# A change to a kernel

A Trainium2 kernel in Tile. Each change is traced through the code before it is run; then its result is given, and at the end why.

## The inputs

From the reference program:

~~~python
D_MODEL = 2048
BATCH = 1
SEQ = 256
DEPTH = 2
CHUNK = 64
Q_BLOCK = 128
N_A = DEPTH // 2
N_B = DEPTH - N_A
PLE_DIM = 256
RMS_EPS = 1e-6
NEG_INF = -1e30
SB_HEAD_DIM = 128
SB_HEADS = D_MODEL // SB_HEAD_DIM
SB_WIDTH = SB_HEADS * SB_HEAD_DIM
QK_NOPE_DIM = 128
QK_ROPE_DIM = 64
V_HEAD_DIM = 128
MLA_HEADS = D_MODEL // V_HEAD_DIM
Q_LORA_RANK = D_MODEL // 4
KV_LORA_RANK = D_MODEL // 4
MLA_WIDTH = MLA_HEADS * V_HEAD_DIM
QK_HEAD_DIM = QK_NOPE_DIM + QK_ROPE_DIM
ROPE_THETA = 10000.0
DEPTH_2 = 1
N_META = 16
MIX_WIDTH = D_MODEL
GLA_WIDTH = MIX_WIDTH // 2
POOL_WIDTH = MIX_WIDTH - GLA_WIDTH
GLA_HEADS = 4
GLA_DV = GLA_WIDTH // GLA_HEADS
GLA_DK = GLA_DV // 2
GLA_KW = GLA_HEADS * GLA_DK
GATE_RANK = 16
GATE_TAU = 16.0
POOL_WINDOWS = (2, 4, 8, 16)
POOL_GROUPS = len(POOL_WINDOWS)
POOL_GC = POOL_WIDTH // POOL_GROUPS
D_FF = 4 * D_MODEL
EPS = 1e-6
D_IN = 2 * GLA_KW + 2 * GLA_WIDTH + GATE_RANK + POOL_WIDTH
_drawn_inputs = setup_inputs
def setup_inputs(seed=0):
    out = dict(first_inputs(seed))
    for name, value in second_inputs(seed + 1).items():
        if name != "x":
            out[name + "_2"] = value
    return out
def setup_inputs(seed=0):
    import zlib
    import numpy as np
    out = dict(_drawn_inputs(seed))
    spreads = {}
    factors = {'norm1_w_2': 5.315,
     'gate_b_2': 6.104,
     'gla_norm_w_2': 8.0,
     'norm2_w_2': 14.298,
     'final_norm_w_2': 7.708,
     'pool_scale_2': 3.217}
    for name, (base, spread) in spreads.items():
        noise = np.random.default_rng([zlib.crc32(name.encode()), seed]).standard_normal(out[name].shape)
        drawn = base * np.exp(spread * noise) if base else spread * noise
        out[name] = __import__('jax').numpy.asarray(drawn.astype(out[name].dtype))
    for name, factor in factors.items():
        out[name] = (out[name] * factor).astype(out[name].dtype)
    return out
~~~

## The kernel

This version passes the check below. Parts that the changes do not touch are left out, as marked.

~~~python
from collections import deque
from contextlib import ExitStack
import numpy as np
import concourse.bass as bass
import concourse.tile as tile
from concourse import mybir
from concourse._compat import with_exitstack
F32 = mybir.dt.float32
F32R = mybir.dt.float32r
U32 = mybir.dt.uint32
AF = mybir.ActivationFunctionType
ALU = mybir.AluOpType
AX = mybir.AxisListType
PSUM = bass.MemoryType.PSUM
P = 128
T = 256
D = 2048
NC = D // P
H = 16
META = 16
T2 = T + META
CH = 64
EPS = 1e-6
NEG = -1e30
WB = 5
RB = 4
LAG = 3
G_PRE0, G_POST0, G_KV, G_PRE1, G_POST1, G_N1, G_N2, G_FW = (16 * i for i in range(8))
G_KVL, G_QL, G_GN, G_PS, G_GB, G_ME, G_MO, G_EPS = 128, 132, 136, 138, 146, 150, 151, 152
NG = 154
C_ID, C_TRI, C_STR, C_GLA, C_ONE, C_COS, C_SIN = 0, 128, 256, 384, 512, 640, 896
NCONST = 1152
GATES_A = {13: (), 14: (), 15: (13, 14, 15)}
BLOCKS_C = [("cl", 0)]
for _h in range(4):
    BLOCKS_C += [("ck", _h), ("cqq", _h), ("cv", 2 * _h), ("cv", 2 * _h + 1), ("cr", 2 * _h), ("cr", 2 * _h + 1)]
BLOCKS_C += [("cp", _n) for _n in range(8)]
GATES_B = (1, 3, 4, 6, 8, 10, 12, 16)
def halves(blocks):
    o = [(name, n, k) for k in range(2) for name, n in blocks[:4]]
    return o + [(name, n, k) for name, n in blocks[4:] for k in range(2)]
def plan():
    o = []
    for g in range(4):
        o += [("av", g, t) for t in range(8)]
        for h in range(4 * g, 4 * g + 4):
            o += [("aq", h, 0), ("aq", h, 1), ("ak", h, 0), ("ak", h, 1)]
            for n in GATES_A.get(h, (h,)):
                o += [("ag", n, 0), ("ag", n, 1)]
    def residual(wo, pp, pg):
        r = halves([(wo, n) for n in range(16)])
        r += [(pp, t, 0) for t in range(4)]
        r += [(pg, n, k) for k in range(2) for n in range(2)]
        r += [(pg, n, k) for n in range(2, 16) for k in range(2)]
        return r
    o += residual("oa", "pp0", "pg0")
    o += halves([("dkv", n) for n in range(5)] + [("cq", n) for n in range(4)])
    o += [("uv", g, t) for g in range(2) for t in range(2)]
    for j in range(8):
        if j in (4, 6):
            o += [("uv", j // 2, 0), ("uv", j // 2, 1)]
        o += [("uq", j, 0), ("uk", j, 0)]
        if j % 2 == 0:
            o += [("ur", j // 2, 0)]
        o += [("bg", n, k) for n in range(GATES_B[j - 1] if j else 0, GATES_B[j]) for k in range(2)]
    o += residual("ob", "pp1", "pg1")
    o += halves(BLOCKS_C)
    o += halves([("oc", n) for n in range(16)])
    for g in range(4):
        o += [("m1", 16 * g + n, k) for n in range(16) for k in range(2)]
        o += [("m2", 16 * g + n, k) for n in range(16) for k in range(2)]
    return o
class Kernel:
    def __init__(self, ctx, tc, wstream):
        self.tc, self.nc = tc, tc.nc
        self.wstream = wstream
        self.plan = plan()
        self.n_dma = self.n_split = self.n_taken = self.n_done = 0
        self.low = None
        self.raw, self.tiles, self.held = {}, {}, set()
        self.ng = 0
        self.slots = {}
        self.bg = deque()
        self.wpool = ctx.enter_context(tc.tile_pool(name="w", bufs=1))
        self.main = ctx.enter_context(tc.tile_pool(name="main", bufs=1))
        self.ps = ctx.enter_context(tc.tile_pool(name="ps", bufs=1, space=PSUM))
        self.x = self.main.tile([P, NC, T], F32, tag="x", name="x")
    def load(self):
        r = self.wpool.tile([P, 1024], F32, tag="raw", name="raw", bufs=RB)
        self.nc.sync.dma_start(out=r, in_=self.wstream[self.n_dma])
        self.raw[self.n_dma] = r
        self.n_dma += 1
    def split(self):
        nc = self.nc
        if self.low is not None:
            lo, r, hi = self.low
            nc.vector.tensor_tensor(out=lo, in0=r, in1=hi.bitcast(F32), op=ALU.subtract)
            self.low = None
        elif self.n_split < min(len(self.plan), self.n_done + WB - 1):
            i = self.n_split
            while self.n_dma < min(len(self.plan), i + RB):
                self.load()
            r = self.raw.pop(i)
            hi = self.wpool.tile([P, 1024], F32R, tag="whi", name="whi", bufs=WB)
            lo = self.wpool.tile([P, 1024], F32R, tag="wlo", name="wlo", bufs=WB)
            nc.scalar.activation(out=hi, in_=r, func=AF.Copy)
            self.tiles[i] = (hi, lo)
            self.low = (lo, r, hi)
            self.n_split += 1
    def take(self, *key):
        i = self.n_taken
        assert self.plan[i] == key, (self.plan[i], key)
        self.n_taken += 1
        while i not in self.tiles or (i == self.n_split - 1 and self.low):
            self.split()
        return self.tiles.pop(i)
    def done(self, n=1):
        self.n_done += n
    def add(self, gen):
        self.bg.append([0, gen])
    def step(self):
        for _ in range(len(self.bg)):
            task = self.bg.popleft()
            if task[0] > 0:
                task[0] -= 1
                self.bg.append(task)
                continue
            try:
                task[0] = (next(task[1]) or 1) - 1
                self.bg.append(task)
            except StopIteration:
                pass
    def tick(self):
        if self.low is None:
            self.split()
            self.step()
        else:
            self.step()
            self.split()
    def until(self, ready):
        while not ready():
            self.step()
    def drain(self):
        while self.bg:
            task = self.bg.popleft()
            if next(task[1], self) is not self:
                self.bg.append(task)
    def psum(self, tag, bufs=1):
        return self.ps.tile([P, 512], F32, tag=tag, name=tag, bufs=bufs)
    def bank(self, tag):
        while tag in self.held:
            yield 1
        self.held.add(tag)
        return self.psum(tag)
    def free(self, tag):
        self.held.discard(tag)
    def slot(self, tag, bufs):
        while self.slots.get(tag, 0) >= bufs:
            yield 1
        self.slots[tag] = self.slots.get(tag, 0) + 1
    def unslot(self, *tags):
        for tag in tags:
            self.slots[tag] -= 1
    def gps(self, n=1):
        self.until(lambda: self.ng + n <= 4)
        self.ng += n
        return self.psum("g", 4)
    def gfree(self, n=1):
        self.ng -= n
    def copy(self, out, in_, scale=1.0):
        self.nc.scalar.activation(out=out, in_=in_, func=AF.Copy, scale=scale)
    def tt(self, out, a, b, op):
        self.nc.vector.tensor_tensor(out=out, in0=a, in1=b, op=op)
    def stt(self, out, a, s, b, op0, op1):
        self.nc.vector.scalar_tensor_tensor(out=out, in0=a, scalar=s, in1=b, op0=op0, op1=op1)
    def ev_sum(self, pool, ps, out, scale=1.0):
        t = pool.tile([P, T], F32, tag="ev", name="ev", bufs=3)
        self.copy(t, ps[:, 0:T], scale)
        yield 1
        if scale == 1.0:
            self.tt(out, ps[:, T : 2 * T], t, ALU.add)
        else:
            self.stt(out, ps[:, T : 2 * T], scale, t, ALU.mult, ALU.add)
        self.gfree()
    def high(self, hi, src, gain=1.0):
        self.copy(hi, src, gain)
    def low_part(self, lo, hi, src, gain=None):
        if gain is None:
            self.tt(lo, src, hi.bitcast(F32), ALU.subtract)
        else:
            self.stt(lo, src, gain, hi.bitcast(F32), ALU.mult, ALU.subtract)
    def pair(self, xp, src, gain=None):
        self.high(xp[:, 0], src, 1.0 if gain is None else gain)
        self.low_part(xp[:, 1], xp[:, 0], src, gain)
    def mm(self, ps, lhsT, rhs, start, stop):
        self.nc.tensor.matmul(ps, lhsT, rhs, start=start, stop=stop)
    def half_ws(self, ps, w, chunks, ktot, xp, rows=slice(0, T), w0=0):
        hi, lo = w
        for kk, c in enumerate(chunks):
            s = slice(w0 + kk * P, w0 + (kk + 1) * P)
            self.mm(ps[:, 0 : 2 * T], hi[:, s], xp[:, c, :, rows], c == 0, False)
            self.mm(ps[:, T : 2 * T], lo[:, s], xp[:, c, 0, rows], False, c == ktot - 1)
    def half_ws3(self, ps, w, chunks, ktot, xp, rows, w0=0):
        hi, lo = w
        for kk, c in enumerate(chunks):
            s = slice(w0 + kk * P, w0 + (kk + 1) * P)
            self.mm(ps, hi[:, s], xp[:, c, 0, rows], c == 0, False)
            self.mm(ps, hi[:, s], xp[:, c, 1, rows], False, False)
            self.mm(ps, lo[:, s], xp[:, c, 0, rows], False, c == ktot - 1)
    def half(self, ps, name, n, h, xp, rows, evac):
        w = self.take(name, n, h)
        for q in range(2):
            chunks = range(8 * h + 4 * q, 8 * h + 4 * q + 4)
            if rows is None:
                self.half_ws(ps, w, chunks, NC, xp, w0=512 * q)
            else:
                ps = ps[:, : rows.stop - rows.start]
                self.half_ws3(ps, w, chunks, NC, xp, rows, w0=512 * q)
            if q == 1:
                self.done()
                if h == 1:
                    self.add(evac(ps))
            self.tick()
    def block(self, name, n, xp, evac, rows=None):
        ps = self.gps()
        for h in range(2):
            self.half(ps, name, n, h, xp, rows, evac)
    def blocks(self, items, mid=None):
        pss = [self.gps() for _ in items[:4]]
        for h in range(2):
            if h == 1 and mid is not None:
                mid()
            for (name, n, xp, evac, rows), ps in zip(items, pss):
                self.half(ps, name, n, h, xp, rows, evac)
        for item in items[4:]:
            self.block(*item)
    def accumulate(self, pool, acc, src, first, engine=None):
        if first:
            self.nc.scalar.activation(out=acc, in_=src, func=AF.Square)
            yield 1
        else:
            sq = pool.tile([P, T], F32, tag="sq", name="sq", bufs=2)
            self.nc.scalar.activation(out=sq, in_=src, func=AF.Square)
            yield 1
            (engine or self.nc.vector).tensor_tensor(out=acc, in0=acc, in1=sq, op=ALU.add)
    def rstd(self, pool, out, ssq, inv_n):
        n = out.shape[-1]
        nc = self.nc
        v = pool.tile([P, T2], F32, tag="rv", name="rv", bufs=1)[:, :n]
        a = pool.tile([P, T2], F32, tag="rva", name="rva", bufs=1)[:, :n]
        nc.vector.tensor_scalar(out=v, in0=ssq, scalar1=inv_n, scalar2=EPS, op0=ALU.mult, op1=ALU.add)
        nc.scalar.activation(out=a, in_=v, func=AF.Ln)
        nc.scalar.activation(out=out, in_=a, func=AF.Exp, scale=-0.5)
        yield 1
        self.stt(a, out, -0.5, out, ALU.mult, ALU.mult)
        self.tt(a, a, v, ALU.mult)
        self.stt(out, a, 1.5, out, ALU.add, ALU.mult)
    def norm(self, pool, acc, inv_n, store, wait=2):
        n = acc.shape[-1]
        yield wait
        ps = yield from self.bank("m")
        self.mm(ps[:, :n], self.ones, acc, True, True)
        yield 1
        out = pool.tile([P, n], F32, tag="nrm", name="nrm")
        yield from self.rstd(pool, out, ps[:, :n], inv_n)
        self.free("m")
        store(out)
    def log_terms(self, l, src, bias=0.0):
        nc = self.nc
        nc.scalar.activation(out=l, in_=src, func=AF.Abs, bias=bias)
        nc.scalar.activation(out=l, in_=l, func=AF.Exp, scale=-1.0)
        nc.scalar.activation(out=l, in_=l, func=AF.Ln, bias=1.0)
    def sigmoid(self, pool, z, out):
        l = pool.tile([P, T], F32, tag="sl", name="sl", bufs=2)
        self.log_terms(l, z)
        yield 1
        self.stt(out, z, 0.0, l, ALU.min, ALU.subtract)
        self.nc.scalar.activation(out=out, in_=out, func=AF.Exp)
        yield 1
    def table(self, name="natural_log_exp_and_others"):
        self.nc.scalar.preload_act_table_set(name)
    def residual(self, wo, pp, pg, ogp, pT, gpost, layer, end_prev, write):
        nc, x = self.nc, self.x
        st = ExitStack()
        S = {}
        def open_pool():
            end_prev()
            S["pool"] = pool = st.enter_context(self.tc.tile_pool(name=f"res{layer}", bufs=1, reuse_waits="tile"))
            S["out"] = pool.tile([P, NC, T], F32, tag="out", name="out")
            S["pp"] = pool.tile([P, NC, T], F32, tag="pp", name="pp")
            S["acc"] = pool.tile([P, T], F32, tag="acc", name="acc")
            praw = pool.tile([P, 2, T], F32, tag="praw", name="praw")
            nc.sync.dma_start(out=praw, in_=pT)
            pxp = pool.tile([P, 2, 2, T], F32R, tag="pxp", name="pxp")
            for c in range(2):
                self.pair(pxp[:, c], praw[:, c])
            S["pxp"] = pxp
        def evac_out(n):
            def gen(ps):
                o = S["out"][:, n]
                yield from self.ev_sum(S["pool"], ps, o)
                yield from self.accumulate(S["pool"], S["acc"], o, n == 0)
            return gen
        self.blocks([(wo, n, ogp, evac_out(n), None) for n in range(NC)], mid=open_pool)
        pool = S["pool"]
        xp = self.main.tile([P, NC, 2, T], F32R, tag="xpa", name="xpa")
        rt = {}
        def pp_tile(t):
            w = self.take(pp, t, 0)
            banks = [self.gps() for _ in range(2)]
            for b in range(2):
                for i in range(2):
                    j = 2 * b + i
                    self.half_ws3(
                        banks[b][:, i * T : (i + 1) * T], w, range(2), 2, S["pxp"], slice(0, T), j * 2 * P
                    )
                if b:
                    self.done()
                c = 4 * t + 2 * b
                self.copy(S["pp"][:, c : c + 2].rearrange("p a f -> p (a f)"), banks[b])
                self.gfree()
                self.tick()
        def chunk(i):
            if i < NC:
                rt[i] = t = pool.tile([P, T], F32, tag="rt", name="rt", bufs=4)
                self.stt(t, S["out"][:, i], gpost[:, i : i + 1], S["rs"], ALU.mult, ALU.mult)
                nc.gpsimd.tensor_tensor(out=x[:, i], in0=x[:, i], in1=t, op=ALU.add)
            c = i - 2
            if 0 <= c < NC:
                self.pair(xp[:, c], x[:, c])
        self.add(self.norm(pool, S["acc"], 1.0 / D, lambda t: S.update(rs=t), wait=1))
        for t in range(4):
            pp_tile(t)
        self.drain()
        self.table("sigmoid_and_others")
        made = 0
        while made < 6:
            chunk(made)
            made += 1
        gates = [self.gps() for _ in range(2)]
        for h in range(2):
            ws = [self.take(pg, n, h) for n in range(2)]
            for kk in range(8):
                c = 8 * h + kk
                while made < min(NC + 2, c + 6):
                    chunk(made)
                    made += 1
                s = slice(kk * P, (kk + 1) * P)
                for n in range(2):
                    hi, lo = ws[n]
                    self.mm(gates[n], hi[:, s], xp[:, c], c == 0, False)
                    self.mm(gates[n][:, T : 2 * T], lo[:, s], xp[:, c, 0], False, c == 15)
                if kk < 7:
                    self.split()
            self.done(2)
        def evac_gate(n):
            def gen(ps):
                z = pool.tile([P, T], F32, tag="gz", name="gz", bufs=3)
                s = pool.tile([P, T], F32, tag="sg", name="sg", bufs=3)
                yield from self.ev_sum(pool, ps, z)
                nc.scalar.activation(out=s, in_=z, func=AF.Sigmoid)
                yield 1
                self.tt(s, s, S["pp"][:, n], ALU.mult)
                nc.gpsimd.tensor_tensor(out=x[:, n], in0=x[:, n], in1=s, op=ALU.add)
                yield 1
                yield from write(n, pool)
            return gen
# ... lines 368 to 373 left out
def kernel_body(ctx, tc, xT, pT, metaT, gains, consts, gw2, poolw, wstream, out):
# ... lines 375 to 377 left out
    with tc.manual_schedule():
        k.table()
        g = main.tile([P, NG], F32, tag="gains", name="g")
# ... lines 381 to 384 left out
        cst = main.tile([P, NCONST], F32, tag="cst", name="cst")
# ... lines 386 to 394 left out
        pa = sA.enter_context(tc.tile_pool(name="pa", bufs=1, reuse_waits="tile"))
        xp = main.tile([P, NC, 2, T], F32R, tag="xpa", name="xpa")
        acc = pa.tile([P, T], F32, tag="acc", name="acc")
        A = {}
        def prep_a():
# ... lines 400 to 406 left out
            tok = pa.tile([P, 2], F32, tag="tok", name="tok")
            k.copy(tok, ps[:, 0:4].rearrange("p (b i) -> p b i", i=2)[:, :, 0])
            k.free("m")
            rst = pa.tile([P, 2], F32, tag="rst", name="rst")
            yield from k.rstd(pa, rst, tok, 1.0 / D)
            A["rst"] = rst
        ogp = None
        vt, qt, kt, sg = {}, {}, {}, {}
        def evac_av(grp, pss):
            def gen():
                while "rst" not in A:
                    yield 1
                v = pa.tile([P, 2, 512], F32, tag="v", name="v", bufs=2)
                for b in range(2):
                    k.copy(v[:, b], pss[b], A["rst"][:, b : b + 1])
                k.gfree(2)
                vt[grp] = v
            return gen()
        def evac_q(h, scale, dst, nm):
            def gen(ps):
                while "rs" not in A:
                    yield 1
                q = pa.tile([P, T], F32, tag=nm, name=nm, bufs=3)
                yield from k.ev_sum(pa, ps, q, scale)
                k.tt(q, q, A["rs"], ALU.mult)
                dst[h] = q
            return gen
        def evac_g(pool, h, st):
            def gen(ps):
                while "rs" not in st:
                    yield 1
                z = pool.tile([P, T], F32, tag="gz", name="gz", bufs=2)
                s = pool.tile([P, T], F32, tag="sg", name="sg", bufs=3)
                yield from k.ev_sum(pool, ps, z)
                k.tt(z, z, st["rs"], ALU.mult)
                yield from k.sigmoid(pool, z, s)
                k.tt(s, s, z, ALU.mult)
                sg[h] = s
            return gen
        def finish_head(pool, h, o, ogp, held):
            yield 1
            if h not in sg:
                src = pool.tile([P, T], F32, tag="oh", name="oh", bufs=held)
                k.copy(src, o[:, 0:T])
                k.free("o")
                yield 1
                while h not in sg:
                    yield 1
                k.tt(src, src, sg.pop(h), ALU.mult)
            else:
                src = pool.tile([P, T], F32, tag="oh", name="oh", bufs=held)
# ... lines 458 to 462 left out
        def attend_a(h):
            while h not in kt:
                yield 1
            yield LAG
# ... lines 467 to 471 left out
            l = pa.tile([P, 384], F32, tag="al", name="al", bufs=1)
            sp = pa.tile([P, 384], F32, tag="sp", name="sp", bufs=2)
            u = pa.tile([P, 384], F32, tag="u", name="u", bufs=2)
            k.log_terms(l, z[:, 0:384])
            yield 1
            k.stt(sp, z[:, 0:384], 0.0, l, ALU.max, ALU.add)
            k.stt(u, z[:, 0:384], 0.0, l, ALU.min, ALU.subtract)
            k.free("z")
            for s in (slice(0, P), slice(256, 384)):
# ... lines 481 to 485 left out
            yield 1
            k.tt(u, u, cum[:, 0:384], ALU.subtract)
            k.free("c")
            nc.scalar.activation(out=u, in_=u, func=AF.Exp)
            yield 1
            for s in (slice(0, P), slice(256, 384)):
# ... lines 492 to 499 left out
        ogp = main.tile([P, NC, 2, T], F32R, tag="xpb", name="xpb")
# ... lines 501 to 503 left out
        for grp in range(4):
            pss = [k.gps() for _ in range(2)]
            for t in range(8):
                w = k.take("av", grp, t)
                for kk in range(2):
# ... lines 509 to 517 left out
                    if made < 16:
                        k.pair(xp[:, made], x[:, made], g[:, G_PRE0 + made : G_PRE0 + made + 1])
                        made += 1
                    if grp == 0 and c == 0:
                        k.add(prep_a())
                    if c == 15:
# ... lines 524 to 531 left out
        def end_a():
            k.drain()
            sA.close()
        acc_x = main.tile([P, T2], F32, tag="accx", name="accx")
        xkv = {}
        def write0(n, pool):
            if not xkv:
                xkv[0] = main.tile([P, NC, 2, T], F32R, tag="xpb", name="xpb")
            xq, gn = xkv[0][:, n], g[:, G_KV + n : G_KV + n + 1]
            k.high(xq[:, 0], x[:, n], gn)
            yield from k.accumulate(pool, acc_x[:, :T], x[:, n], n == 0, nc.gpsimd)
            k.low_part(xq[:, 1], xq[:, 0], x[:, n], gn)
        st = k.residual("oa", "pp0", "pg0", ogp, pT[0], g[:, G_POST0 : G_POST0 + 16], 0, end_a, write0)
        sB = ExitStack()
        B = {}
        def open_b():
            k.drain()
            st.close()
            k.table()
            B["p"] = pb = sB.enter_context(tc.tile_pool(name="pb", bufs=1, reuse_waits="tile"))
            B["xp"] = main.tile([P, NC, 2, T], F32R, tag="xpa", name="xpa")
            k.add(k.norm(pb, acc_x[:, :T], 1.0 / D, lambda t: B.update(rs=t)))
            k.add(prep_b())
        def prep_b():
            for c in range(NC):
                gn = g[:, G_PRE1 + c : G_PRE1 + c + 1]
                k.high(B["xp"][:, c, 0], x[:, c], gn)
                if c % 3 == 2 or c == 15:
                    yield 1
                    for j in range(c // 3 * 3, c + 1):
                        gn = g[:, G_PRE1 + j : G_PRE1 + j + 1]
                        k.low_part(B["xp"][:, j, 1], B["xp"][:, j, 0], x[:, j], gn)
            B["ready"] = True
        def evac_lat(name, n, gain):
            def gen(ps):
                while "rs" not in B:
                    yield 1
                pb = B["p"]
                if n == 0:
                    B["raw"] = pb.tile([P, 2, 512], F32, tag="v", name="lat", bufs=2).rearrange(
                        "p a (b f) -> p (a b) f", f=T
                    )
                    B["lacc"] = pb.tile([P, T], F32, tag="k", name="lacc", bufs=4)
# ... lines 575 to 578 left out
                if n == 3:
# ... lines 580 to 583 left out
                    rs = pb.tile([P, T], F32, tag="q", name="lrs", bufs=4)
                    yield from k.rstd(pb, rs, m[:, :T], 1.0 / 512)
                    k.free("m")
                    xpl = pb.tile([P, 4, 2, T], F32R, tag=name, name=name)
# ... lines 588 to 595 left out
        def rope(dst, a):
            pb = B["p"]
            sw = pb.tile([P, T], F32, tag="sl", name="rsw", bufs=2)
            k.copy(sw[0:64], a[64:128])
            nc.vector.tensor_copy(sw[64:128], a[0:64])
            yield 1
            k.tt(sw, sw, sinT, ALU.mult)
            k.tt(a, a, cosT, ALU.mult)
            k.tt(dst, a, sw, ALU.add)
        def evac_kr(ps):
            while "rs" not in B:
                yield 1
            pb = B["p"]
            a = pb.tile([P, T], F32, tag="ra", name="ra")
            yield from k.ev_sum(pb, ps, a)
            k.tt(a, a, B["rs"], ALU.mult)
            kr = pb.tile([P, T], F32, tag="sl", name="krr", bufs=2)
            yield from rope(kr, a)
            for i, col in enumerate((G_ME, G_MO)):
                B["kr", i] = t = pb.tile([P, T], F32, tag=f"kr{i}", name=f"kr{i}")
                nc.vector.tensor_scalar(out=t, in0=kr, scalar1=g[:, col : col + 1], scalar2=None, op0=ALU.mult)
        gkv, gql = g[:, G_KVL : G_KVL + 4], g[:, G_QL : G_QL + 4]
        k.blocks([("dkv", n, xkv[0], evac_lat("ckv", n, gkv), None) for n in range(4)], mid=open_b)
        k.block("dkv", 4, xkv[0], evac_kr)
        k.until(lambda: "ready" in B)
# ... lines 621 to 623 left out
        ogp = main.tile([P, NC, 2, T], F32R, tag="xpb", name="xpb")
        qscale = 192**-0.5
        vt, qt, kt, qr = {}, {}, {}, {}
        def evac_uv(grp, pss):
            v = pb.tile([P, 2, 512], F32, tag="v", name="v", bufs=2)
            for b in range(2):
                k.copy(v[:, b], pss[b])
            k.gfree(2)
            vt[grp] = v
            return
            yield
        def evac_u(h, scale, dst, nm):
            def gen(ps):
                q = pb.tile([P, T], F32, tag=nm, name=nm, bufs=4)
                yield from k.ev_sum(pb, ps, q, scale)
                dst[h] = q
            return gen
        def evac_ur(j):
            def gen(ps):
                a = pb.tile([P, T], F32, tag="ra", name="ra")
                yield from k.ev_sum(pb, ps, a, qscale)
                q = pb.tile([P, T], F32, tag="qr", name="qr", bufs=2)
                yield from rope(q, a)
                qr[j] = q
            return gen
        def attend_b(h):
            while not (h in kt and h in qt and h // 2 in qr):
                yield 1
            yield LAG
# ... lines 653 to 658 left out
            yield 1
            nc.vector.memset(s[0:64, 64:128], NEG)
            nc.vector.memset(s[0:64, 320:384], NEG)
            nm = pb.tile([P, 2], F32, tag="nm", name="nm", bufs=2)
            sm = pb.tile([P, 2], F32, tag="sm", name="sm", bufs=2)
            w = pb.tile([P, 384], F32, tag="w", name="w", bufs=2)
            for i, c in enumerate((slice(0, 128), slice(128, 384))):
                nc.vector.tensor_reduce(out=nm[:, i : i + 1], in_=s[:, c], axis=AX.X, op=ALU.max, negate=True)
            for i, c in enumerate((slice(0, 128), slice(128, 384))):
                nc.scalar.activation(
                    out=w[:, c], in_=s[:, c], func=AF.Exp, bias=nm[:, i : i + 1], accum_out=sm[:, i : i + 1]
                )
            k.free("z")
            yield 1
            nc.vector.reciprocal(out=sm, in_=sm)
            for i, c in enumerate((slice(0, 128), slice(128, 384))):
                nc.vector.tensor_scalar(
                    out=w[:, c], in0=w[:, c], scalar1=sm[:, i : i + 1], scalar2=None, op0=ALU.mult
                )
            yield LAG
# ... lines 679 to 682 left out
            wts = pb.tile([P, 384], F32, tag="wts", name="wts", bufs=2)
# ... lines 684 to 692 left out
        def small2(name, j, xpl, evacs):
            w = k.take(name, j, 0)
            pss = [k.gps() for _ in range(2)]
            for i in range(2):
                k.half_ws(pss[i], w, range(4), 4, xpl, w0=i * 512)
                if i:
                    k.done()
                k.add(evacs[i](pss[i]))
                k.tick()
# ... lines 702 to 723 left out
        for j in range(8):
# ... lines 725 to 731 left out
            for h in hs:
                k.add(attend_b(h))
            for n in range(GATES_B[j - 1] if j else 0, GATES_B[j]):
                k.block("bg", n, B["xp"], evac_g(pb, n, B))
        def end_b():
            k.drain()
            sB.close()
        xc = {}
        def write1(n, pool):
            gn = g[:, G_N1 + n : G_N1 + n + 1]
            if not xc:
                xc[0] = main.tile([P, NC, 2, T2], F32R, tag="xpb", name="xpb")
                mt = pool.tile([P, NC, META], F32, tag="mt", name="mt")
                nc.sync.dma_start(out=mt, in_=metaT)
                xc["mt"] = mt
                msq = pool.tile([P, NC, META], F32, tag="msq", name="msq")
                nc.scalar.activation(out=msq, in_=mt, func=AF.Square)
                nc.vector.tensor_reduce(
                    out=acc_x[:, 0:META], in_=msq.rearrange("p c t -> p t c"), axis=AX.X, op=ALU.add
                )
# ... lines 752 to 759 left out
        C = {}
        def open_c():
            k.drain()
            st.close()
            C["p"] = pc = sC.enter_context(tc.tile_pool(name="pc", bufs=1, reuse_waits="tile"))
            k.table()
            k.add(k.norm(pc, acc_x, 1.0 / D, lambda t: C.update(rs=t)))
            C["glr"] = pc.tile([P, T2], F32, tag="glr", name="glr")
            C["gw2"] = pc.tile([P, 512], F32, tag="gw2", name="gw2")
            nc.sync.dma_start(out=C["gw2"], in_=gw2)
            C["reset"] = pc.tile([P, T2], F32, tag="reset", name="reset")
            nc.vector.memset(C["reset"], 1.0)
            nc.vector.memset(C["reset"][:, META:].rearrange("p (n c) -> p n c", c=CH)[:, :, 0:1], 0.0)
            C["mix"] = main.tile([P, NC, 2, T], F32R, tag="xpa", name="xpa")
            C["sm"] = pc.tile([P, 2, P], F32, tag="sm", name="sm")
            nc.vector.memset(C["sm"], 0.0)
        full, toks = slice(0, T2), slice(META, T2)
        def evac_lr(ps):
            while "rs" not in C:
                yield 1
            k.tt(C["glr"], ps, C["rs"], ALU.mult)
            k.gfree()
        def evac_ck(h):
            def gen(ps):
                while "rs" not in C:
                    yield 1
                yield from k.slot("k", 2)
                C["k", h] = C["p"].tile([P, T2], F32, tag="k", name="k", bufs=2)
                k.tt(C["k", h], ps, C["rs"], ALU.mult)
                k.gfree()
            return gen
        def evac_cq(h):
            def gen(ps):
                while "rs" not in C:
                    yield 1
                yield from k.slot("q", 2)
                C["q", h] = C["p"].tile([P, T], F32, tag="q", name="q", bufs=2)
                k.stt(C["q", h], ps, P**-0.5, C["rs"][:, META:], ALU.mult, ALU.mult)
                k.gfree()
            return gen
        def evac_v(h, j):
            def gen(ps):
                while "rs" not in C:
                    yield 1
                pc = C["p"]
                t = pc.tile([P, T2], F32, tag="vt", name="vt", bufs=2)
# ... lines 806 to 813 left out
                if j == 0:
                    yield from k.slot("v", 2)
                    C["v_", h] = pc.tile([P, 2, 256], F32, tag="v", name="v", bufs=2)
                    C["vm_", h] = pc.tile([META, 256], F32, tag="vm", name="vm", bufs=2)
# ... lines 818 to 824 left out
        def evac_r(n):
            def gen(ps):
                pc = C["p"]
                yield from k.slot("r", 4)
                z = pc.tile([P, T], F32, tag="gz", name="gz", bufs=2)
                s = pc.tile([P, T], F32, tag="r", name="r", bufs=4)
                k.tt(z, ps, C["rs"][:, META:], ALU.mult)
                k.gfree()
                yield from k.sigmoid(pc, z, s)
                k.tt(s, s, z, ALU.mult)
                C["r", n] = s
            return gen
        def gla_head(h):
            pc = C["p"]
            tl = lambda nm, n=T2: pc.tile([P, n], F32, tag=nm, name=nm, bufs=1)
            if ("v", h) not in C:
                while ("v", h) not in C:
                    yield 1
                yield LAG
# ... lines 844 to 850 left out
            yield 1
            nc.vector.tensor_scalar(out=zm, in0=zg, scalar1=b, scalar2=0.0, op0=ALU.add, op1=ALU.min)
            k.free("z")
            k.tt(zm, zm, l, ALU.subtract)
            G = tl("G")
            nc.vector.tensor_tensor_scan(
                out=G, data0=C["reset"], data1=zm, initial=0.0, op0=ALU.mult, op1=ALU.add
            )
            kd, eg, en = tl("gl"), tl("eg"), tl("en", T)
            Gx = G[:, META:].rearrange("p (n c) -> p n c", c=CH)
            k.tt(kd[:, 0:META], G[:, META - 1 : META].to_broadcast([P, META]), G[:, 0:META], ALU.subtract)
            k.tt(
                kd[:, META:].rearrange("p (n c) -> p n c", c=CH),
                Gx[:, :, CH - 1 : CH].to_broadcast([P, 4, CH]),
                Gx,
                ALU.subtract,
            )
            nc.scalar.activation(out=eg, in_=G, func=AF.Exp, scale=1 / 16)
            nc.scalar.activation(out=en, in_=G[:, META:], func=AF.Exp, scale=-1 / 16)
            nc.scalar.activation(out=kd, in_=kd, func=AF.Exp, scale=1 / 16)
            yield 1
            qd, ki = tl("qd", T), tl("ki", T)
# ... lines 873 to 886 left out
            ke, kem = tl("en", T), pc.tile([META, P], F32, tag="kem", name="kem")
# ... lines 888 to 891 left out
            for b in range(2):
                nc.vector.copy_predicated(sm[:, b], glam.bitcast(U32), sc[:, b * P : (b + 1) * P])
            k.free("z")
            yield LAG
            S = [tl(f"S{n}", 256) for n in range(4)]
            d = {}
            for tag, ns in (("m", (1, 3)), ("c", (0,)), ("z", (2,))):
                ds = yield from k.bank(tag)
                for i, n in enumerate(ns):
                    d[n] = ds[:, i * 256 : (i + 1) * 256]
                    if n == 0:
                        k.mm(d[n], kem, vm, True, True)
                    else:
                        b, r = divmod(n - 1, 2)
                        r = slice(r * CH, (r + 1) * CH)
                        k.mm(d[n], ke[r, b * P : (b + 1) * P], vh[r, b], True, True)
            yield 1
            nc.vector.tensor_copy(S[0], d[0])
            for n in range(1, 4):
                e = META + CH * n - 1
# ... lines 912 to 932 left out
        def gla_out(h, o):
            pc = C["p"]
            tl = lambda nm, n=T2: pc.tile([P, n], F32, tag=nm, name=nm, bufs=1)
            yield 1
            O = tl("O", 512)
            sq = tl("osq", 512)
            k.copy(O, o)
            nc.scalar.activation(out=sq, in_=o, func=AF.Square)
            k.free("o")
            yield 1
# ... lines 943 to 949 left out
            k.free("m")
            while ("r", 2 * h + 1) not in C:
                yield 1
            for j in range(2):
# ... lines 954 to 964 left out
        def gla():
            for h in range(4):
                yield from gla_head(h)
                yield 1
        def evac_pu(n):
            def gen(ps):
                pc = C["p"]
                if n % 2 == 0:
                    C["pu"] = pc.tile([P, 2, T2], F32, tag="pu", name="pu", bufs=2)
                    C["pw"] = pc.tile([P, 2, 256], F32, tag="pw", name="pw", bufs=2)
                    nc.sync.dma_start(out=C["pw"], in_=poolw[:, ORDER[n // 2]])
                k.tt(C["pu"][:, n % 2], ps, C["rs"], ALU.mult)
                k.gfree()
                if n % 2:
                    yield 1
                    yield from pool_group(n // 2, C["pu"], C["pw"])
            return gen
        ORDER = (3, 2, 1, 0)
        def pool_group(i, pu, pw):
# ... lines 984 to 988 left out
            while nw < w:
                lo = first + nw
                if 2 * nw == w:
                    lo = META
                t = pc.tile([P, 2, T2], F32, tag=tags[0], name=tags[0], bufs=1)
                k.tt(t[:, :, lo:], cur[:, :, lo:], cur[:, :, lo - nw : T2 - nw], ALU.add)
                cur, first, nw = t, lo, 2 * nw
                tags.reverse()
            y = pc.tile([P, 2, T], F32, tag="py", name="py", bufs=1)
            k.stt(y, cur[:, :, META:], 1.0 / w, pu[:, :, META:], ALU.mult, ALU.subtract)
            yield LAG
            ps = yield from k.bank("m")
# ... lines 1001 to 1019 left out
        def item(name, n):
            evac, rows = {
                "cl": lambda: (evac_lr, full),
                "ck": lambda: (evac_ck(n), full),
                "cqq": lambda: (evac_cq(n), toks),
                "cv": lambda: (evac_v(n // 2, n % 2), full),
                "cr": lambda: (evac_r(n), toks),
                "cp": lambda: (evac_pu(n), full),
            }[name]()
            return (name, n, xc[0], evac, rows)
        def start_c():
            open_c()
            k.add(gla())
        k.blocks([item(*b) for b in BLOCKS_C], mid=start_c)
        sD = ExitStack()
        E = {}
        def open_d():
            k.drain()
            sC.close()
            E["p"] = pd = sD.enter_context(tc.tile_pool(name="pd", bufs=1, reuse_waits="tile"))
            E["acc"] = pd.tile([P, T], F32, tag="acc", name="acc")
            E["z"] = main.tile([P, NC, 2, T], F32R, tag="xpb", name="xpb")
            E["h"] = pd.tile([P, NC, T], F32, tag="h", name="h")
        def evac_oc(n):
            def gen(ps):
                pd = E["p"]
                t = pd.tile([P, T], F32, tag="t", name="t", bufs=2)
                yield from k.ev_sum(pd, ps, t)
                k.tt(x[:, n], x[:, n], t, ALU.add)
                z, gn = E["z"][:, n], g[:, G_N2 + n : G_N2 + n + 1]
                k.high(z[:, 0], x[:, n], gn)
                yield from k.accumulate(pd, E["acc"], x[:, n], n == 0)
                k.low_part(z[:, 1], z[:, 0], x[:, n], gn)
            return gen
        k.until(lambda: C.get("heads") == 4)
        k.blocks([("oc", n, C["mix"], evac_oc(n), None) for n in range(NC)], mid=open_d)
        def norm_d():
            pd = E["p"]
            yield 2
            ps = yield from k.bank("m")
            ssq = ps[:, :T]
            k.mm(ssq, k.ones, E["acc"], True, True)
            yield 1
            E["rs2"] = rs2 = pd.tile([P, T], F32, tag="rs2", name="rs2")
            nc.vector.tensor_scalar(out=rs2, in0=ssq, scalar1=1.0 / D, scalar2=EPS, op0=ALU.mult, op1=ALU.add)
            nc.vector.reciprocal(out=rs2, in_=rs2)
            k.free("m")
        def evac_m1(n):
            def gen(ps):
                pd = E["p"]
                u = pd.tile([P, T], F32, tag="u", name="u", bufs=2)
                yield from k.ev_sum(pd, ps, u)
                k.stt(u, u, 0.0, u, ALU.max, ALU.mult)
                z = E["hid"][:, n]
                k.high(z[:, 0], u)
                yield 1
                k.low_part(z[:, 1], z[:, 0], u)
            return gen
        def evac_m2(grp, n):
            def gen(ps):
                pd = E["p"]
                h = E["h"][:, n]
                if grp == 0:
                    yield from k.ev_sum(pd, ps, h)
                else:
                    k.tt(h, ps[:, 0:T], h, ALU.add)
                    k.tt(h, ps[:, T : 2 * T], h, ALU.add)
# ... lines 1087 to 1095 left out
        for grp in range(4):
            E["hid"] = hid = main.tile([P, NC, 2, T], F32R, tag="xpa", name="xpa")
            for n in range(NC):
                k.block("m1", 16 * grp + n, E["z"], evac_m1(n))
                if grp == 0 and n == 1:
                    k.add(norm_d())
            k.drain()
# ... lines 1103 to 1109 left out
        for i in range(4):
            o = pd.tile([P, 4, T], F32, tag="fo", name="fo", bufs=4)
            for j in range(4):
                eng = nc.gpsimd if j == 0 else nc.vector
                eng.tensor_tensor(out=o[:, j], in0=E["h"][:, 4 * i + j], in1=fin["rs"], op=ALU.mult)
            nc.sync.dma_start(out=out[:, 4 * i : 4 * i + 4], in_=o)
        sD.close()
def _ws(w, kt):
    K, N = w.shape
    a = w.reshape(K // (kt * P), kt, P, N // P, P)
    return a.transpose(3, 0, 2, 1, 4).reshape(N // P, K // (kt * P), P, kt * P)
def _mv(w):
    K, N = w.shape
    a = w.reshape(K // 256, 2, P, N // 512, 512)
    return a.transpose(3, 0, 2, 1, 4).reshape(N // 512, K // 256, P, 1024)
def _small(w):
    K, N = w.shape
    nb = 1024 // K
    a = w.reshape(K // P, P, N // (nb * P), nb, P)
    return a.transpose(2, 1, 3, 0, 4).reshape(N // (nb * P), 1, P, 1024)
def _weights(i):
# ... lines 1131 to 1166 left out
    t["m2"] = np.concatenate([_ws(m2[j], 8) for j in range(4)], 0)
    order = plan()
    return np.stack([t[name][a, b] for name, a, b in order])
def _cols(v):
    return np.asarray(v).reshape(-1, P).T
def _gains(i):
    e = np.zeros((P, 1), np.float32)
    me, mo = e.copy(), e.copy()
    me[0:32], me[64:96] = 1, 1
    mo[32:64], mo[96:128] = 1, 1
    parts = [
        _cols(i["norm_pre"][0]), _cols(i["norm_post"][0]), _cols(i["kv_norm"]), _cols(i["norm_pre"][1]),
        _cols(i["norm_post"][1]), _cols(i["norm1_w_2"][0]), _cols(i["norm2_w_2"][0]), _cols(i["final_norm_w_2"]),
        _cols(i["kv_latent_norm"]), _cols(i["q_latent_norm"][0]), _cols(i["gla_norm_w_2"][0]),
        _cols(i["pool_scale_2"][0]), _cols(i["gate_b_2"][0]), me, mo, e, e,
    ]
    return np.ascontiguousarray(np.concatenate(parts, 1), dtype=np.float32)
def _consts():
    f = np.float32
    i = np.arange(P)
    ident = np.eye(P, dtype=f)
    tri = (i[:, None] > i[None, :]).astype(f)
    strict = (i[None, :] > i[:, None]).astype(f)
    gla = ((i[:, None] <= i[None, :]) & (i[:, None] // CH == i[None, :] // CH)).astype(f)
    ones = np.ones((P, P), f)
    inv = f(1.0) / np.power(f(10000.0), np.arange(0, 64, 2, dtype=f) / f(64), dtype=f)
    ang = np.arange(T, dtype=f)[:, None] * inv[None, :]
    cos, sin = np.cos(ang).T, np.sin(ang).T
    c = np.concatenate([cos] * 4, 0)
    s = np.concatenate([-sin, -sin, sin, sin], 0)
    return np.ascontiguousarray(np.concatenate([ident, tri, strict, gla, ones, c, s], 1), dtype=f)
def kernel(**inputs):
# ... lines 1199 to 1218 left out
    args = [
        nc.dram_tensor(n, a.shape, _mybir.dt.from_np(a.dtype), kind="ExternalInput").ap()
        for n, a in arrays.items()
    ]
    out = nc.dram_tensor("out", (P, NC, T), F32, kind="ExternalOutput").ap()
# ... lines 1224 to 1229 left out
~~~

## The check

Each version is built for the chip and then run in the instruction-level simulator with its race detector on. The run must end, and the outputs must be finite and agree with the reference within bounds. A version can fail by a data race, a semaphore race, a deadlock, NaN or inf, wrong values, a read of memory that it has not written, or a refusal by the build. The simulator fills memory that was never written with NaN and refuses most reads of bytes that still belong to an earlier tile. Tile gives a tile its slot at its first write; tiles of one tag take their slots in the order in which the code first writes them, while other ready work may be reordered; a deadlock over slots is found when the kernel is built.

## Change 1, to the kernel above

~~~diff
--- before.py
+++ after.py
@@ -76,7 +76,7 @@
         self.wstream = wstream
         self.plan = plan()
         self.n_dma = self.n_split = self.n_taken = self.n_done = 0
-        self.low = None
+        self.low = deque()
         self.raw, self.tiles, self.held = {}, {}, set()
         self.ng = 0
         self.slots = {}
@@ -90,29 +90,33 @@
         self.nc.sync.dma_start(out=r, in_=self.wstream[self.n_dma])
         self.raw[self.n_dma] = r
         self.n_dma += 1
-    def split(self):
-        nc = self.nc
-        if self.low is not None:
-            lo, r, hi = self.low
-            nc.vector.tensor_tensor(out=lo, in0=r, in1=hi.bitcast(F32), op=ALU.subtract)
-            self.low = None
-        elif self.n_split < min(len(self.plan), self.n_done + WB - 1):
+    def split_high(self):
+        if self.n_split < min(len(self.plan), self.n_done + WB - 1):
             i = self.n_split
             while self.n_dma < min(len(self.plan), i + RB):
                 self.load()
             r = self.raw.pop(i)
             hi = self.wpool.tile([P, 1024], F32R, tag="whi", name="whi", bufs=WB)
             lo = self.wpool.tile([P, 1024], F32R, tag="wlo", name="wlo", bufs=WB)
-            nc.scalar.activation(out=hi, in_=r, func=AF.Copy)
+            self.nc.scalar.activation(out=hi, in_=r, func=AF.Copy)
             self.tiles[i] = (hi, lo)
-            self.low = (lo, r, hi)
+            self.low.append((i, lo, r, hi))
             self.n_split += 1
+    def split_low(self, n):
+        while len(self.low) > n:
+            _, lo, r, hi = self.low.popleft()
+            self.nc.vector.tensor_tensor(out=lo, in0=r, in1=hi.bitcast(F32), op=ALU.subtract)
+    def split(self):
+        self.split_high()
+        self.split_low(0)
     def take(self, *key):
         i = self.n_taken
         assert self.plan[i] == key, (self.plan[i], key)
         self.n_taken += 1
-        while i not in self.tiles or (i == self.n_split - 1 and self.low):
-            self.split()
+        if i not in self.tiles:
+            self.split_high()
+        if self.low and self.low[-1][0] <= i:
+            self.split_low(0)
         return self.tiles.pop(i)
     def done(self, n=1):
         self.n_done += n
@@ -131,12 +135,10 @@
             except StopIteration:
                 pass
     def tick(self):
-        if self.low is None:
-            self.split()
-            self.step()
-        else:
-            self.step()
-            self.split()
+        n = self.n_split
+        self.split_high()
+        self.step()
+        self.split_low(self.n_split - n)
     def until(self, ready):
         while not ready():
             self.step()
~~~

### Trace

1. The diff, hunk by hunk.
- Hunk 1: `self.low` becomes a deque of pending low parts.
- Hunk 2: `split` is cut into `split_high` (loads on tag "raw", `bufs=RB`=4; ScalarE copy into "whi"; tile() of "wlo", both `bufs=WB`=5) and `split_low(n)` (VectorE subtract into "wlo"). `split` does both. `take` calls `split_high` once and tests `self.low[-1][0] <= i`.
- Hunk 3: `tick` does one `split_high`, `step`, then `split_low(self.n_split - n)`. No shapes, PSUM banks or pool sizes change.

2. The queue length. In `tick`, `self.n_split - n` is 1 if a high was made, else 0. After a tick `low` holds at most one entry, the high just made. `split` leaves it empty. In `take`, `split_high` can append a second entry when i is missing. The new entry then has index i, so `low[-1][0] <= i` holds and everything is flushed. Between calls `low` therefore has length 0 or 1, and `low[-1]` equals `low[0]`.

3. Can `take` return a tile whose `lo` is unwritten? That needs a pending entry i behind a newer last entry. Two entries exist only inside `tick`, between `split_high` and `split_low`, while `step` runs generators. The printed generators (`ev_sum`, `evac_*`, `rope`, `norm`, `gla`) do not call `take`. The printed calls to `take` sit in `half`, `pp_tile`, the gate loop, the "av" loop and `small2`, all in straight code. With one entry j: j == i flushes, and j > i means i was flushed earlier. An entry j < i means i = n_split, which is the missing case of step 2. Every `lo` is written before its matmul is traced.

4. Does one `split_high` in `take` always yield tile i? If i is not in `tiles`, then n_split ≤ i. All indices below i were taken, so n_split = i. The call succeeds if `i < n_done + WB - 1`, meaning fewer than 4 tiles are taken and not yet done. The old `while` needed the same condition or it would spin for ever. The order of `take` and `done` is fixed by straight code and is unchanged, so `self.tiles.pop(i)` finds its key. Worst printed case: `ws = [self.take(pg, n, h) for n in range(2)]` has i = n_done + 1 < n_done + 4.

5. First trips. The "av" loop body is partly left out, and its tick and done calls are not guessed. The `half` pattern is run instead, from zero.
- `take(0)`: loads raw 0..3 (`n_dma < 0 + 4`), high 0, low 0.
- q=0 tick: bound 0+4, i=1, load 4, high 1; `split_low(1)` leaves [1].
- q=1: `done` gives n_done=1; tick: i=2, load 5, high 2, low = [1,2], `split_low(1)` writes low 1.
- `take(1)`: last entry 2 > 1, no flush needed.
- tick: i=3, load 6, high 3, low 2. `done` (2); tick: i=4, load 7, high 4, low 3.
- `take(2)`; tick: i=5 < 6, high 5, low 4. `done` (3); tick: i=6 < 7, high 6, low 5.
- `take(3)`; tick: 7 < 7 fails, `split_low(0)` writes low 6. `done` (4); tick: high 7.
From there the stream alternates one high and one low per tick. At the end n_split reaches `len(self.plan)`, no high is made, and the last entry is flushed by `split_low(0)` or `take`.

6. Slots of "whi" and "wlo". Index i is split only while i ≤ n_done + 3. The live indices are n_done..n_done+3, four of five slots. Tile i reuses the slot of i−5, whose matmuls precede its `done`. No conflict arises here.

7. Slots of "raw". Four slots, handed out in order of first write. The readers of raw r are high r (ScalarE) and low r (VectorE, `in0=r`). `split_high` for index i loads up to `n_dma = i + RB`, that is raw i+3, before anything else. At that point raw i, i+1 and i+2 are loaded and unread, so raw i+3 can only take the slot of raw i−1.
- Old code: a high was made only with `self.low is None`. Low i−1, the last reader of raw i−1, was already traced before load i+3.
- New code, second tick of step 5: i=2, and load 5 is traced while low 1 is still pending. Raw 1 (still to be read), 2, 3, 4 and 5 make five tiles for four slots in program order.

8. Does that close a cycle? Load i+3 on the sync queue must wait for the release of raw i−1, which depends on low i−1, traced later on VectorE. Low i−1 needs raw i−1, high i−1, a "wlo" slot (step 6), and whatever VectorE work precedes it.
- Between the load and low i−1 the code traces high i and the `step` work.
- High i reads raw i, loaded three loads earlier, so it does not wait on load i+3.
- The step work on VectorE reads mainly PSUM results of tiles ≤ the taken index and ScalarE results, and besides these `x`, constants and its own earlier results. None of these needs raw i+3.
- The sync queue is blocked behind load i+3. A sync DMA traced in the same `step` and consumed on VectorE before low i−1 would close a loop.

9. The sync DMAs inside generators.
- `write1`: `nc.sync.dma_start(out=mt, in_=metaT)`, then at once `activation(out=msq, in_=mt, Square)` and `nc.vector.tensor_reduce(... in_=msq ...)`, with no yield between them. All three fall in one `step`.
- If that tick has traced load i+3 with low i−1 pending, the order is: sync load i+3, then DMA mt; VectorE reduce, then low i−1. The chain is load i+3 → release of raw i−1 → low i−1 → (strict FIFO on VectorE, as the Trainium skill page "PSUM — Partial Sum Buffer" states) reduce → Square → DMA mt → load i+3 issued first on sync. Under `tc.manual_schedule()` that is a cycle, provided that particular tick has two highs in a row.
- `evac_pu`: the `pw` DMA is consumed in a later step, so it closes no cycle.

10. Does the `write1` tick have two highs in a row? In the gate loop seven `split()` calls fill up to n_done+3 with `low` empty. After the second `self.done(2)` the lead is short by two. The lines that follow are left out (368–373); by the plan they run pg blocks 2..15, and the ticks are counted by the `half` pattern.
- Tick 1: high a, `low` empty before it.
- Tick 2 (after done): high a+1, pending a.
- Tick 3: high a+2, pending a+1.
- Tick 4 (after done): high a+3, pending a+2.
- Tick 5: no high.
For `evac_gate(0)`, step 1 is the copy, step 2 the add and Sigmoid, step 3 the multiply and GpSimd add, and step 4 enters `write1(0)`. If it is added right after the gate loop, step 4 is tick 4, a double-high tick, and the cycle of step 9 forms. The point of `add` is not printed.

11. Weighing. Values, operands and space are unchanged, and every `lo` is written before use (steps 3, 4, 6). The certain new fact is five "raw" tiles needed in four slots in traced order, from the second tick on (step 7). Under a manual schedule that load has no free slot until a later instruction runs. The count in step 10 also places the `mt` DMA and its VectorE reduce inside such a window, which gives a true wait cycle. The forecast is a deadlock over "raw" slots, found at build; it is less than certain because the `add` of `evac_gate(0)` is unprinted.

Verdict before the run: it deadlocks (chance of passing: 27 in 100).

### Result

The version deadlocked.

~~~text
DeadlockException: Deadlock detected!
Tile raw_9817 (needed by I-9818, InstDMACopy from kernel.py::90) is waiting for a slot of tag 'raw' (without tag= or offset=, a tile's tag is its name) of pool 'w' (bufs=4); all of that tag's slots are held by raw_9712, raw_9760, raw_9781, raw_9799.
If the tiles on a line above must be live at the same time, raise bufs= for their tag or give some of them another tag.
  line 1226, in kernel: with _tile.TileContext(nc) as tc:
~~~

## Trying a fix

Step 7 found it: `raw_9817` is the fifth tile, while `raw_9712`, `raw_9760`, `raw_9781` and `raw_9799` fill `bufs=4`; I-9818 is `load`'s DMA. Steps 9 and 10 likely give the site, `write1`. The repair must count pending lows in the prefetch bound, needing no extra space.

~~~diff
--- before.py
+++ after.py
@@ -94,5 +94,5 @@
         if self.n_split < min(len(self.plan), self.n_done + WB - 1):
             i = self.n_split
-            while self.n_dma < min(len(self.plan), i + RB):
+            while self.n_dma < min(len(self.plan), i + RB - len(self.low)):
                 self.load()
             r = self.raw.pop(i)
~~~

With low i-1 pending, loads now stop at raw i+2, which takes the slot of raw i-2; that low is already traced. With nothing pending, raw i+3 takes the slot of raw i-1, also finished. No load waits on later code, and raw i is always loaded before its high. Space and values stay as they were. The remaining risk is a second fault in left-out lines that the deadlock hid. Chance of passing: 92 in 100.

The patched version passed the check.

The run confirms that the smaller bound removes the deadlock; it does not prove that `write1` was the site, a guess resting on left-out lines. The patch cures the fault for the check; the patched version was not run on a chip. It gives up one load of prefetch while a low is pending. "must count pending lows" is too strong: loading only once the pending low is traced, or a fifth slot of tag `raw` with `RB` left at 4, where space allows, would also keep the load from waiting on a later reader.

## Why change 1 failed

While raw o is the oldest still to be read, a load past raw o + `RB` - 1 waits for a reader that is traced after it; it deadlocks where that reader in turn waits behind the load. The rule comes from the code: "raw" has `bufs=RB`, and the subtract with `in0=r` is a raw tile's last reader. Before the change, `split` made a high only when `self.low` was None, so the slot that a new load waited for already had its last reader traced.

On a chip. The build stops while the instructions are being ordered, so no program exists and nothing reaches a chip.

The trace in hindsight. Step 7 decided it, and steps 9 and 10 supplied the likely cycle through `mt`. The counts in steps 5 and 10 recount correctly.

Step 3 is too wide in "Two entries exist only inside `tick`": by the code `take` can also hold two, when i is missing and an entry is pending, as step 2 says, and flushes both; `split` can do the same when a tick has left one entry pending and the bound still allows a high.

Step 5 applied the `half` pattern in place of the left-out "av" loop, so step 11's "from the second tick on" is not shown for this kernel. Step 10 rested on the unprinted `add` of `evac_gate(0)`. The pass of the patched version bears out the bound of step 7, but does not tell which DMA closed the cycle.

To carry over. When a change delays the last reader of a prefetched tile, recount the prefetch bound from the oldest tile still to be read against `bufs`. If a load must wait on a later-traced reader, look for a DMA on the same queue whose consumer is traced before that reader.
